# A change to a kernel

A Trainium2 kernel in raw Bass. Each change is traced through the code before it is run; then its result is given, and at the end why.

## The inputs

From the reference program:

~~~python
D_MODEL = 1024
BATCH = 1
SEQ = 1024
DEPTH = 1
DEC_BATCH = 8
DEC_SEQ = 1
PAST_LEN = 8192
PAGE_SIZE = 128
CONV_DIM = D_MODEL // 2
CONV_GROUPS = 8
CONV_WIDTH = 3
N_HEADS = 8
V_HEAD_DIM = (D_MODEL - CONV_DIM) // N_HEADS
QK_NOPE_DIM = 64
QK_ROPE_DIM = 32
Q_RANK = 384
KV_RANK = 256
MIX_DIM = CONV_DIM + N_HEADS * V_HEAD_DIM
IN_DIM = 3 * CONV_DIM + Q_RANK + KV_RANK + QK_ROPE_DIM
D_FF = -(-8 * D_MODEL // 768) * 256
ROPE_THETA = 10000.0
Q_BLOCK = 128
LN_EPS = 1e-5
RMS_EPS = 1e-6
ALPHA = (2 * DEPTH) ** 0.25
BETA = (8 * DEPTH) ** -0.25
SM_SCALE = (QK_NOPE_DIM + QK_ROPE_DIM) ** -0.5
NEG_INF = -1e30
kernel_name = 'hymba_conv_mla_deepnorm_adaln_step'
_drawn_inputs = setup_inputs
def setup_inputs(seed: int = 0) -> dict:
    key = jax.random.key(seed)
    ks = jax.random.split(key, 26)
    f32 = jnp.float32
    n_pages = PAST_LEN // PAGE_SIZE
    n_phys = (5 * DEC_BATCH * n_pages) // 4
    def nrm(k, shape, s):
        return jax.random.normal(k, shape, f32) * s
    page_table = jax.random.permutation(ks[5], n_phys)[:DEC_BATCH * n_pages].reshape(DEC_BATCH, n_pages).astype(jnp.int32)
    return {
        'x_prompt': nrm(ks[0], (BATCH, SEQ, D_MODEL), 1.0),
        'x_sample': nrm(ks[1], (DEC_BATCH, DEC_SEQ, D_MODEL), 1.0),
        'cache_latent': nrm(ks[2], (DEPTH, n_phys, PAGE_SIZE, KV_RANK), 1.0),
        'cache_k_rope': nrm(ks[3], (DEPTH, n_phys, PAGE_SIZE, QK_ROPE_DIM), 1.0),
        'state_conv': nrm(ks[4], (DEPTH, DEC_BATCH, CONV_WIDTH - 1, CONV_DIM), 1.0),
        'page_table': page_table,
        'c_prompt': nrm(ks[6], (BATCH, D_MODEL), 1.0),
        'c_sample': nrm(ks[7], (DEC_BATCH, D_MODEL), 1.0),
        'w_ada': nrm(ks[8], (DEPTH, D_MODEL, 6 * D_MODEL), 0.1 * D_MODEL ** -0.5),
        'b_ada': nrm(ks[9], (DEPTH, 6 * D_MODEL), 0.01),
        'w_in': nrm(ks[10], (DEPTH, D_MODEL, IN_DIM), D_MODEL ** -0.5),
        'conv_w': nrm(ks[11], (DEPTH, CONV_WIDTH, CONV_DIM), CONV_WIDTH ** -0.5),
        'g_q': 1.0 + nrm(ks[12], (DEPTH, Q_RANK), 0.02),
        'g_kv': 1.0 + nrm(ks[13], (DEPTH, KV_RANK), 0.02),
        'w_uq': nrm(ks[14], (DEPTH, Q_RANK, N_HEADS, QK_NOPE_DIM + QK_ROPE_DIM), Q_RANK ** -0.5),
        'w_uk': nrm(ks[15], (DEPTH, KV_RANK, N_HEADS, QK_NOPE_DIM), KV_RANK ** -0.5),
        'w_uv': nrm(ks[16], (DEPTH, KV_RANK, N_HEADS, V_HEAD_DIM), KV_RANK ** -0.5),
        'w_o': nrm(ks[17], (DEPTH, MIX_DIM, D_MODEL), BETA * MIX_DIM ** -0.5),
        'ln1_g': 1.0 + nrm(ks[18], (DEPTH, D_MODEL), 0.02),
        'ln1_b': nrm(ks[19], (DEPTH, D_MODEL), 0.01),
        'w_gate': nrm(ks[20], (DEPTH, D_MODEL, D_FF), D_MODEL ** -0.5),
        'w_up': nrm(ks[21], (DEPTH, D_MODEL, D_FF), D_MODEL ** -0.5),
        'w_down': nrm(ks[22], (DEPTH, D_FF, D_MODEL), BETA * D_FF ** -0.5),
        'ln2_g': 1.0 + nrm(ks[23], (DEPTH, D_MODEL), 0.02),
        'ln2_b': nrm(ks[24], (DEPTH, D_MODEL), 0.01),
    }
def setup_inputs(seed=0):
    import zlib
    import numpy as np
    out = dict(_drawn_inputs(seed))
    spreads = {}
    factors = {'cache_latent': 8.0,
     'cache_k_rope': 8.0,
     'g_q': 8.0,
     'g_kv': 2.703,
     'ln1_g': 2.79,
     'ln1_b': 5.432,
     'ln2_g': 2.904,
     'ln2_b': 5.696}
    for name, (base, spread) in spreads.items():
        noise = np.random.default_rng([zlib.crc32(name.encode()), seed]).standard_normal(out[name].shape)
        drawn = base * np.exp(spread * noise) if base else spread * noise
        out[name] = __import__('jax').numpy.asarray(drawn.astype(out[name].dtype))
    for name, factor in factors.items():
        out[name] = (out[name] * factor).astype(out[name].dtype)
    return out
~~~

## The kernel

This version passes the check below. Parts that the changes do not touch are left out, as marked.

~~~python
from contextlib import ExitStack
import concourse.bass as bass
from concourse import mybir
F32 = mybir.dt.float32
F32R = mybir.dt.float32r
I32 = mybir.dt.int32
U32 = mybir.dt.uint32
ALU = mybir.AluOpType
ACT = mybir.ActivationFunctionType
AX_X = mybir.AxisListType.X
P = 128
D = 1024
KD = D // P
SEQ = 1024
NS = 8
# ... lines 16 to 20 left out
QR, KVR = 384, 256
# ... lines 22 to 24 left out
PAST = 8192
NPG = PAST // PAGE
NAT = QR + KVR + ROPE
# ... lines 28 to 32 left out
class Order:
    def __init__(self, eng, sem, base=0):
        self.eng, self.sem, self.base, self.n = eng, sem, base, 0
# ... lines 36 to 39 left out
    def wait(self):
        self.eng.wait_ge(self.sem, self.base + self.n)
    def then(self, ins):
        self.mark(ins).wait()
def wait(eng, sem, value):
    if not isinstance(value, int) or value > 0:
        eng.wait_ge(sem, value)
class Core:
    def __init__(self, nc, ctx):
        self.nc, self.ctx = nc, ctx
        self.stage_sems = []
        self.ps = ctx.enter_context(nc.psum_tensor("ps", [P, 8, 512], F32))
        self.ident = self.sb("ident", [P, P])
        self.modT = self.sb("modT", [P, 6 * KD, NS + 1])
# ... lines 54 to 56 left out
    def sem(self, name):
        self.stage_sems.append(self.nc.alloc_semaphore(name=name))
        return self.stage_sems[-1]
# ... lines 60 to 65 left out
TOK = 16
NGR = NS * PAST // (P * TOK)
GPS = NGR // NS
# ... lines 69 to 81 stand in the diff
        def sb(name, shape, dt=F32):
            return scope.enter_context(nc.sbuf_tensor(name, shape, dt))
        sem = core.sem
        ps, ident, modT = core.ps, core.ident, core.modT
        ring = sb("ring", [P, RING, TOK * KVR])
        kraw = sb("kr_raw", [P, RING, TOK, ROPE])
# ... lines 88 to 98 left out
        o_all = sb("o_all", [P, 2, GPS, KVR + 1])
# ... lines 100 to 104 left out
        mod_part = sb("mod_part", [P, 2, 512])
        gather4 = sb("gather4", [P, NS + 1])
# ... lines 107 to 113 left out
        bT = sb("bT", [P, 6 * KD])
# ... lines 115 to 132 left out
        m4 = sb("m4", [P, 2, GPS])
        e4 = sb("e4", [P, 2, GPS])
        o_row = sb("o_row", [P, 2, OW])
        lat_s, kr_s, s_new, q32, zk, idx = S["lat_s"], S["kr_s"], S["s_new"], S["q32"], S["zk"], S["idx"]
        TILES_AT, PTURN, PO, SUM, MOD = range(4), 4, 5, 6, 7
# ... lines 138 to 144 stand in the diff
        ada_sum, mod_out, ident_ok, idx_ok = sem("ada_sum"), sem("mod_out"), S["ident_ok"], sem("idx_ok")
        act1, pe1, dve1, out1 = sem("act1"), sem("pe1"), sem("dve1"), sem("out1")
        dve1_order, kn_read = sem("dve1_order"), sem("kn_read")
# ... lines 148 to 154 left out
        w_ada = io["w_ada"][0].rearrange("(k p) n -> p k n", p=P)
# ... lines 156 to 158 left out
        A = {n: i + 1 for i, n in enumerate(["silu_c", "nat_part", "sq_q", "sq_kv", "root"])}
        E = {n: i + 1 for i, n in enumerate(["cT", "bxT", "wukT0", "wukT1", "wukT2", "wukT3", "proj_part", "proj",
                                             "cqT", "latT", "q", "qT", "q_lat", "q_blocks", "k_new"])}
        V = {n: i + 1 for i, n in enumerate(["bxT", "cT", "wukT", "uT", "mean", "cqn", "lat", "kr",
                                             "cqT", "latT", "q", "qT", "q_lat"])}
        SLOTS = NGR + 6
# ... lines 165 to 185 stand in the diff
                sp.dma_start(crow[0:NS, :], io["c_sample"]).then_inc(c_in, 16)
                sp.dma_start(crow[NS:NS + 1, :], io["c_prompt"]).then_inc(c_in, 16)
                sp.dma_start(brow[:], io["b_ada"].rearrange("l (m p) -> (l m) p", p=P)).then_inc(b_in, 16)
                def store(s):
                    if s == NS - 1:
                        sp.wait_ge(merged_last, 1)
                    else:
                        sp.wait_ge(merged, s + 1)
# ... lines 194 to 211 stand in the diff
                sp.wait_ge(o_free[1], 64 * (NS // 2))
            @block.gpsimd
            def _(pool):
                for g in range(PAGE // TOK):
                    pool.dma_start(S["pt"][g::PAGE // TOK, :].rearrange("q (s j) -> q s j", j=GPS),
                                   io["page_table"].rearrange("s (q j) -> q s j", j=GPS)).then_inc(S["pt_in"], 16)
                pool.iota(S["row"][:], [[0, 1]], base=0, channel_multiplier=1).then_inc(S["row_ok"], 1)
# ... lines 219 to 222 left out
                def join(s):
                    pool.wait_ge(e_out, s + 1)
                    pool.wait_ge(o_out, GPS * (s + 1))
                    acc = o_row[:, s % 2, 0:KVR + 1]
                    pool.tensor_scalar(acc, o_all[:, s % 2, 0], e4[:, s % 2, 0:1], None, ALU.mult).then_inc(merging, 1)
                    for f in range(1, GPS):
                        part = o_all[:, s % 2, f]
                        pool.tensor_scalar(part, part, e4[:, s % 2, f:f + 1], None, ALU.mult).then_inc(merging, 1)
                        pool.wait_ge(merging, (2 * GPS - 2) * s + 2 * f)
                        last = pool.tensor_tensor(acc, acc, part, ALU.add)
                        if f < GPS - 1:
# ... lines 234 to 240 stand in the diff
                        pool.wait_ge(weighed, g - RING + 1)
                    ap = idx[:, g:g + 1].bitcast(U32)
                    pool.indirect_dma_start(buffer("group", g), None, lat_rows_d,
                                            bass.IndirectOffsetOnAxis(ap=ap, axis=0),
                                            bounds_check=n_rows - 1).then_inc(lat_in[g % RING], 16)
                    pool.indirect_dma_start(kraw[:, g % RING].rearrange("p i d -> p (i d)"), None, kr_rows_d,
                                            bass.IndirectOffsetOnAxis(ap=ap, axis=0),
                                            bounds_check=n_rows - 1).then_inc(kraw_in[g % RING], 16)
                    if g % GPS == 3 and g > 2 * GPS:
                        join(g // GPS - 2)
                join(NS - 2)
            @block.scalar
            def _(act):
# ... lines 254 to 262 left out
                def row(n):
                    act.wait_ge(ada_sum, n + 1)
                    wait(act, ada_turned, n - 1)
                    act.activation(mod_part[:, n % 2], ps[:, mod_row(n), :], ACT.Copy).then_inc(row_out, 1)
                for n in range(FIRST):
                    row(n)
# ... lines 269 to 271 left out
                act.wait_ge(pe1, E["proj"])
                act.activation(sq[:], ps[0:NS, 3, 0:QR], ACT.Square, accum_out=stat[:, 0:1]).then_inc(act1, 1)
                act.wait_ge(act1, A["sq_q"])
# ... lines 275 to 280 stand in the diff
                        act.wait_ge(weighed, g + 1)
                        act.activation(o_all[:, g // GPS % 2, g % GPS, 0:KVR], ps[:, PO, 0:KVR], ACT.Copy).then_inc(o_out, 1)
                    if chunk_at(t) is not None:
                        row(chunk_at(t))
                    g = t - 2
                    if 0 <= g < NGR:
                        act.wait_ge(mx_out, g + 1)
                        wait(act, p_turned, g)
                        if g % GPS == 0:
                            wait(act, merged, g // GPS - 1)
                        act.activation(p_sb[:].rearrange("p i a n -> p a i n"),
                                       ps[:, SUM, :].rearrange("p (a i n) -> p a i n", a=4, i=4), ACT.Exp,
                                       bias=m4[:, g // GPS % 2, g % GPS:g % GPS + 1], scale=-1.0,
                                       accum_out=o_all[:, g // GPS % 2, g % GPS, KVR:]).then_inc(exp_out, 1)
                    if t % GPS == 3 and t > GPS:
                        s = t // GPS - 1
# ... lines 297 to 300 left out
                    for half in range(2):
                        g = t - 1
                        if 0 <= g < NGR:
# ... lines 304 to 307 left out
                        if half == 0 and 0 <= g < NGR:
# ... lines 309 to 316 left out
            def _(pe):
# ... lines 318 to 329 left out
                for b in range(4):
                    for j in range(4):
                        h, k = 2 * b + j // 2, j % 2
                        last = pe.transpose(ps[0:NOPE, 4 + b, j * P:(j + 1) * P], w_uk[:, k, h * NOPE:(h + 1) * NOPE], ident[:])
# ... lines 334 to 352 stand in the diff
                        pe.wait_ge(gather_set, 1)
                    for m in range(4):
                        last = pe.matmul(ps[:, bank, m * 9:m * 9 + 9], mod_part[:, n % 2, m * P:(m + 1) * P], gather4[:],
                                         start=True, stop=True)
                    last.then_inc(ada_turned, 1)
                for n in range(FIRST):
                    modulate(n)
                    if n:
                        turn_mod(n - 1)
                turn_mod(FIRST - 1)
                pe.wait_ge(wn_in, 16)
                pe.wait_ge(dve1, V["uT"])
# ... lines 365 to 368 left out
                    at = 32 * (k % 4)
                    last = pe.matmul(ps[at:at + 32, 4, 0:NAT - QR], uT[:, k, :], w_nat[:, k, QR:], start=k < 4, stop=k >= 4)
                last.then_inc(pe1, 1)
# ... lines 372 to 377 stand in the diff
                last.then_inc(pe1, 1)
                pe.wait_ge(dve1, V["kr"])
                for k in range(KV):
                    last = pe.transpose(ps[:, 4, k * NS:(k + 1) * NS], lat_s[:, k * P:(k + 1) * P], ident[0:NS, 0:NS])
                last.then_inc(pe1, 1)
                pe.wait_ge(wq_in, 16)
                pe.wait_ge(dve1, V["cqT"])
                for k in range(KQ):
                    for b in range(2):
# ... lines 387 to 392 stand in the diff
                last.then_inc(pe1, 1)
                pe.wait_ge(dve1, V["qT"])
                for k in range(KV):
# ... lines 396 to 399 left out
                pe.wait_ge(dve1, V["q_lat"])
                for b in range(4):
                    last = pe.matmul(ps[:, 2, b * P:(b + 1) * P], q_pick[:, b, :], q_lat[:], start=True, stop=True)
                last.then_inc(pe1, 1)
# ... lines 404 to 409 stand in the diff
                    wait(pe, s_out, 2 * g)
                    for half in range(2):
                        for a in TILES_AT:
                            rows = slice(32 * a, 32 * a + 32)
                            for c in range(4):
                                b = 4 * half + c
                                pe.matmul(ps[32 * c:32 * c + 32, a, :], q32[rows, s, b, :], latT[rows, g % 2, :, b, :],
                                          start=half == 0, stop=False)
                    for a in TILES_AT:
                        rows = slice(32 * a, 32 * a + 32)
                        k_rope = krT[rows, g % 2].rearrange("p i n -> p (i n)")
                        for c in range(4):
                            at = slice(c * P, (c + 1) * P)
# ... lines 423 to 447 left out
                for t in range(NGR + 3):
                    if 0 <= t - 3:
                        weigh(t - 3)
                    if chunk_at(t) is not None:
                        modulate(chunk_at(t))
                    if 0 <= t - 2 < NGR:
                        add_up(t - 2)
                    if 0 <= t - 1 < NGR:
                        score(t - 1)
                    if chunk_at(t) is not None:
                        turn_mod(chunk_at(t))
                    if 0 <= t - 2 < NGR:
                        turn_p(t - 2)
            @block.vector
            def _(dve):
# ... lines 463 to 469 left out
                order.mark(dve.tensor_scalar(S["row"][:], S["row"][:], PAGE // TOK - 1, None, ALU.bitwise_and))
                order.then(dve.tensor_scalar(S["idx"][:], S["pt"][:], PAGE // TOK, None, ALU.mult))
                dve.tensor_tensor(S["idx"][:], S["idx"][:], S["row"][:].to_broadcast([P, NGR]), ALU.add).then_inc(idx_ok, 1)
                dve.wait_ge(ident_ok, 2)
                order.mark(dve.tensor_tensor(gather4[:], ident[:, 0:9], ident[:, 32:41], ALU.add))
                order.then(dve.tensor_tensor(gather_half[:], ident[:, 64:73], ident[:, 96:105], ALU.add))
                dve.tensor_tensor(gather4[:], gather4[:], gather_half[:], ALU.add).then_inc(gather_set, 1)
                dve.wait_ge(pe1, E["bxT"])
                order.mark(dve.tensor_copy(bT[:], ps[:, 3, 128:176]))
                dve.tensor_copy(xT[:].rearrange("p k s -> p (k s)"), ps[:, 3, 256:320]).then_inc(dve1, 1)
                dve.wait_ge(padded, 2)
                dve.tensor_copy(cT[:, :, 0:NS + 1], ps[:, 0, 0:72].rearrange("p (k s) -> p k s", s=9)).then_inc(dve1, 1)
# ... lines 482 to 484 left out
                last.then_inc(dve1, 1)
                order.mark(dve.tensor_copy(q_pick[:].rearrange("p b (a d) -> p b a d", a=4),
                                           ident[:].rearrange("p (b d) -> p b d", b=4).unsqueeze(2).to_broadcast([P, 4, 4, 32])))
                order.mark(dve.tensor_tensor(minus[:], ident[:, 0:32], ident[:, 32:64], ALU.add))
                order.then(dve.tensor_tensor(minus_half[:], ident[:, 64:96], ident[:, 96:128], ALU.add))
                order.then(dve.scalar_tensor_tensor(minus[:], minus[:], -1.0, minus_half[:], ALU.mult, ALU.subtract))
                dve.memset(pT[:], 0.0).then_inc(pT_clear, 1)
                for b in range(2):
# ... lines 493 to 499 stand in the diff
                    mod(n)
                dve.wait_ge(mod_out, FIRST)
                order.then(dve.tensor_scalar(modT[:, KD:2 * KD], modT[:, KD:2 * KD], 1.0, None, ALU.add))
                dve.wait_ge(dve1, V["bxT"])
                order.then(dve.tensor_tensor(xT[:], xT[:], modT[:, KD:2 * KD, 0:NS], ALU.mult))
                dve.tensor_tensor(uT[:, :, 0:NS], xT[:], modT[:, 0:KD, 0:NS], ALU.add).then_inc(dve1, 1)
                dve.wait_ge(act1, A["sq_kv"])
                dve.wait_ge(small_in, 48)
                order.mark(dve.tensor_scalar(stat[:, 2:3], stat[:, 0:1], 1.0 / QR, RMS_EPS, ALU.mult, ALU.add))
                dve.tensor_scalar(stat[:, 3:4], stat[:, 1:2], 1.0 / KVR, RMS_EPS, ALU.mult, ALU.add).then_inc(dve1, 1)
                dve.wait_ge(act1, A["root"])
                order.then(dve.reciprocal(stat[:, 4:6], stat[:, 4:6]))
                dve.scalar_tensor_tensor(cqn[:], ps[0:NS, 3, 0:QR], stat[:, 4:5], g_q[:], ALU.mult, ALU.mult).then_inc(dve1, 1)
                dve.scalar_tensor_tensor(lat_s[:], ps[0:NS, 4, 0:KVR], stat[:, 5:6], g_kv[:], ALU.mult, ALU.mult).then_inc(dve1, 1)
# ... lines 514 to 519 left out
                order.mark(dve.tensor_tensor(kr_s[:, 0:16], t1[:, 0], t2[:, 0], ALU.subtract))
                dve.tensor_tensor(kr_s[:, 16:32], t1[:, 1], t2[:, 1], ALU.add).then_inc(dve1, 1)
                dve.wait_ge(dve1, V["kr"])
                order.wait()
                dve.wait_ge(pe1, E["cqT"])
                dve.tensor_copy(cqT[:].rearrange("p k s -> p (k s)"), ps[:, 5, 0:KQ * NS]).then_inc(dve1, 1)
                dve.wait_ge(pe1, E["latT"])
                dve.tensor_copy(new_latT[:].rearrange("p k s -> p (k s)"), ps[:, 4, 0:KV * NS]).then_inc(dve1, 1)
# ... lines 528 to 533 left out
                cosb, sinb = (x.unsqueeze(1).to_broadcast([NS, H, 16]) for x in (cos, sin))
# ... lines 535 to 539 left out
                dve.tensor_tensor(q[:, :, NOPE + 16:], t1[:], t2[:], ALU.add).then_inc(dve1, 1)
                dve.wait_ge(dve1, V["q"])
                dve.wait_ge(pe1, E["qT"])
                dve.tensor_copy(qT[:].rearrange("p h s -> p (h s)"), ps[0:HD, 5, 0:H * NS]).then_inc(dve1, 1)
# ... lines 544 to 547 left out
                dve.tensor_copy(q_lat[:], ps[:, 6, 0:P]).then_inc(dve1, 1)
                dve.wait_ge(pe1, E["q_blocks"])
                for k in range(KV):
                    src = ps[:, 2, :].rearrange("p (b k h s) -> p k s b h", b=4, k=KV, h=H)[:, k]
# ... lines 552 to 557 stand in the diff
                                  rows_of(g)[:, at].rearrange("p i d -> p (i d)"))
                for t in range(SLOTS):
                    if t < NGR:
                        dve.wait_ge(lat_in[t % RING], 16 * (t // RING + 1))
# ... lines 562 to 565 left out
                    if 0 <= g < NGR:
                        dve.wait_ge(summed, g + 1)
                        if g % GPS == 0:
                            wait(dve, e_out, g // GPS - 1)
                        dve.tensor_reduce(m4[:, g // GPS % 2, g % GPS:g % GPS + 1], ps[:, SUM, :], AX_X, ALU.min).then_inc(mx_out, 1)
                    if t < NGR:
                        turn_rows(t, 2)
                        turn_rows(t, 3)
                        dve.wait_ge(kraw_in[t % RING], 16 * (t // RING + 1))
                        dve.transpose(krT[:, t % 2].rearrange("p i n -> p (i n)"),
                                      kraw[:, t % RING].rearrange("p i d -> p (i d)")).then_inc(turned, 1)
                    if chunk_at(t) is not None:
                        mod(chunk_at(t))
                    if t == 1:
                        order.mark(dve.tensor_copy(kn[:, :, 0:NOPE], ps[0:NS, MOD, :].rearrange("p (h d) -> p h d", d=NOPE)))
                        order.then(dve.tensor_copy(kn[:, :, NOPE:], kr_s[:].unsqueeze(1).to_broadcast([NS, H, ROPE])))
                        order.then(dve.tensor_tensor(prod, q[:], kn, ALU.mult))
                        dve.tensor_reduce(s_new[:], prod, AX_X, ALU.add).then_inc(kn_read, 1)
                    if t % GPS == 2 and t > GPS:
                        s = t // GPS - 1
# ... lines 586 to 592 stand in the diff
                step = Order(dve, last_order)
                dve.wait_ge(e_out, NS)
                dve.wait_ge(o_out, NGR)
                step.then(dve.tensor_scalar(final, parts[:, 0], e4[:, (NS - 1) % 2, 0:1], None, ALU.mult))
                for f in range(1, GPS):
                    last = dve.scalar_tensor_tensor(final, parts[:, f], e4[:, (NS - 1) % 2, f:f + 1], final, ALU.mult, ALU.add)
                    if f < GPS - 1:
                        step.then(last)
                last.then_inc(merged_last, 1)
class DecodeJoin:
    def __init__(self, core, scope, S):
        self.core, self.lat_s, self.s_new, self.last_stored = core, S["lat_s"], S["s_new"], S["last_stored"]
# ... lines 605 to 614 left out
    def fetch(self, eng, io):
        eng.wait_ge(self.last_stored, 64)
        for s in range(NS):
            eng.dma_start(self.rows[s * H:(s + 1) * H], io["o_scratch"][s].rearrange("f h w -> h f w")).then_inc(self.rows_in, 16)
        for h in range(H):
            eng.dma_start(self.lat_rows[h::H, :], self.lat_s[:]).then_inc(self.rows_in, 16)
            eng.dma_start(self.s_rows[h::H, :], self.s_new[:, h:h + 1]).then_inc(self.rows_in, 16)
    def weigh(self, dve):
# ... lines 623 to 632 left out
        for f in range(PARTS):
            order.then(dve.scalar_tensor_tensor(fin[:], self.rows[:, f, 0:KVR + 1], e_all[:, f:f + 1], fin[:], ALU.mult, ALU.add))
# ... lines 635 to 639 left out
    def turn(self, pe, bank):
        pe.wait_ge(self.normed, 1)
        for k in range(KV):
            last = pe.transpose(self.core.ps[:, bank, k * 64:(k + 1) * 64], self.fin[:, k * P:(k + 1) * P],
                                self.core.ident[0:64, 0:64])
        last.then_inc(self.turned, 1)
    def copy_turned(self, dve, bank):
        dve.wait_ge(self.turned, 1)
        dve.tensor_copy(self.oT[:].rearrange("p k s h -> p (k s h)"), self.core.ps[:, bank, 0:KV * 64]).then_inc(self.oT_out, 1)
    def value(self, pe, bank):
        pe.wait_ge(self.oT_out, 1)
        for h in range(H):
            for k in range(KV):
                last = pe.matmul(self.core.ps[0:VD, bank, h * NS:(h + 1) * NS], self.w_uv[:, k, h * VD:(h + 1) * VD],
                                 self.oT[:, k, :, h], start=k == 0, stop=k == KV - 1)
        last.then_inc(self.valued, 1)
    def copy_values(self, dve, bank):
        dve.wait_ge(self.valued, 1)
        for odd in range(2):
            src = self.core.ps[0:VD, bank, 0:H * NS].rearrange("p (k o s) -> p k o s", o=2, s=NS)[:, :, odd, :]
# ... lines 660 to 662 left out
def phase_input(core, io, M):
    nc = core.nc
    ps, ident, modT, U, Mc = core.ps, core.ident, core.modT, M["U"], M["Mc"]
    sem = core.sem
    NT = SEQ // P
    HALF = KD // 2
    with ExitStack() as scope:
# ... lines 670 to 675 left out
        first = over(("x_nat", [P, 2, D], F32), ("wn_raw", [P, 2, NAT], F32), ("u32", [P, 512], F32))
        (w_uv,) = over(("w_uv_s", [P, KV, H * VD], F32))
        whl_odd, raw = over(("wc_odd", [P, 2, KD, P], F32R), ("wc_raw", [P, 2, HALF, P], F32))
        x_nat, wn_raw, u32 = first
# ... lines 680 to 701 left out
        stored = [sem("nb_stored0"), sem("nb_stored1")]
# ... lines 703 to 719 left out
        def wait_read(eng, u):
            n, c = u // 3, u % 3
            if n % 3 < 2:
                eng.wait_ge(read, 6 * (n // 3) + 3 * (n % 3) + c + 1)
            else:
                eng.wait_ge(gated, 3 * (n // 3) + c + 1)
        with nc.Block() as block:
            @block.sync
            def _(sp):
# ... lines 729 to 757 left out
                for t in range(NT):
                    sp.wait_ge(normed, t + 1)
                    sp.dma_start(lat_d[t], cn[:, t % 2, QR:QR + KVR]).then_inc(stored[t % 2], 16)
                    sp.dma_start(kr_d[t], cn[:, t % 2, QR + KVR:]).then_inc(stored[t % 2], 16)
# ... lines 762 to 771 left out
                for s in stored:
                    sp.wait_ge(s, 16 * NT)
            @block.tensor
            def _(pe):
# ... lines 776 to 794 left out
                def project(t):
                    pe.wait_ge(u_lo, 2 * t + 2)
                    wait(pe, normed, t - 1)
                    for b, at in ((0, slice(0, QR)), (1, slice(QR, NAT))):
# ... lines 799 to 846 left out
            def token_cols(t):
                return slice(t * P, (t + 1) * P)
            @block.scalar
            def _(act):
# ... lines 851 to 898 left out
                for n in range(NC):
# ... lines 900 to 902 left out
                    if n == 0:
                        for s in stored:
                            act.wait_ge(s, 16 * NT)
                    if n % 3 == 0:
                        for c, (t0, tn) in enumerate(CH):
# ... lines 908 to 911 left out
                    if n % 3 == 2:
                        for c, (t0, tn) in enumerate(CH):
# ... lines 914 to 924 left out
            def _(dve):
                order = Order(dve, order_s)
                usorder = Order(dve, us_order)
                def modulate(t, h):
                    n = 2 * t + h
                    x = ps[:, XB + h, :].rearrange("p (k n) -> p k n", n=P)
                    at = u32[:].rearrange("p (k n) -> p k n", n=P)
                    scale, shift = (modT[:, f * KD + 4 * h:f * KD + 4 * h + 4, NS:NS + 1].to_broadcast([P, 4, P]) for f in (1, 0))
                    dve.wait_ge(x_turned, n + 1)
                    wait(dve, u_lo, n)
                    dve.tensor_tensor(at, x, scale, ALU.mult).then_inc(x_scaled, 1)
                    dve.wait_ge(x_scaled, n + 1)
                    dve.tensor_tensor(at, at, shift, ALU.add).then_inc(x_32, 1)
# ... lines 938 to 955 left out
                modulate(0, 0)
                low_w(0)
                modulate(0, 1)
# ... lines 959 to 976 left out
                for t in range(NT):
# ... lines 978 to 983 left out
                    dve.tensor_scalar(st[:, 3:4], st[:, 1:2], 1.0 / KVR, RMS_EPS, ALU.mult, ALU.add).then_inc(mean, 1)
                    order.mark(dve.tensor_copy(kin[:], ps[:, b + 1, KVR:KVR + ROPE]))
                    if t >= 2:
                        dve.wait_ge(turned, t - 1)
                        dve.wait_ge(stored[t % 2], 32 * (t // 2))
# ... lines 989 to 1048 left out
def phase_prompt_attention(core, io, M):
    nc = core.nc
    ps, ident = core.ps, core.ident
    sem = core.sem
    cqT, latT, krT, Ma = M["cqT"], M["latT"], M["krT"], M["Ma"]
    NT = SEQ // P
    SLOT3 = 3
    with ExitStack() as scope:
# ... lines 1057 to 1060 left out
        V = sb("V", [P, SLOT3, NT, P], F32R)
# ... lines 1062 to 1112 left out
        def count(item):
            kind, i, c, bank = item
# ... lines 1115 to 1117 left out
        with nc.Block() as block:
# ... lines 1119 to 1142 left out
            def _(pool):
# ... lines 1144 to 1149 left out
                def rotary(item):
                    kind, g, c, bank = item
                    tok = slice(c * 512, (c + 1) * 512)
                    pool.wait_ge(r_out, count(item))
                    pool.tensor_tensor(r1[NOPE:HD], r1[NOPE:HD], r2[NOPE:HD], ALU.add).then_inc(r_sum, 1)
# ... lines 1155 to 1169 left out
            def _(act):
# ... lines 1171 to 1180 left out
                def item_hi(item):
                    kind, i, c, bank = item
                    act.wait_ge(proj, INDEX[item] + 1)
                    tok = slice(c * 512, (c + 1) * 512)
                    if kind == "q":
                        act.activation(QT[0:NOPE, 0, tok], ps[0:NOPE, bank, :], ACT.Copy, scale=-SM).then_inc(q_hi, 1)
# ... lines 1187 to 1195 left out
                def rotary_hi(item):
                    kind, g, c, bank = item
# ... lines 1198 to 1249 left out
            def _(pe):
                last_in = {}
                def project(item):
                    kind, i, c, bank = item
# ... lines 1254 to 1342 left out
            def _(dve):
# ... lines 1344 to 1350 left out
                def item_lo(item):
                    kind, i, c, bank = item
                    tok = slice(c * 512, (c + 1) * 512)
                    if kind == "q":
# ... lines 1355 to 1358 left out
                        dve.tensor_tensor(r2[NOPE:HD], ps[HD:P, bank, :], trig[HD:P, tok], ALU.mult).then_inc(r_out, 1)
# ... lines 1360 to 1388 left out
                def out(k):
# ... lines 1390 to 1392 left out
                    dve.tensor_tensor(o_sum, ps[0:VD, OUT, 0:2 * P], o_low, ALU.add).then_inc(o_summed, 1)
# ... lines 1394 to 1428 left out
class Norm:
    def __init__(self, core, sb, name, x_rows, g, b, banks, buffers, pool_cols):
        self.core, self.banks, self.x_rows = core, banks, x_rows
# ... lines 1432 to 1435 left out
        self.g = sb(name + "_g", [P, D])
# ... lines 1437 to 1446 left out
    def load_gb(self, eng):
        eng.dma_start(self.g[:], self.g_d.partition_broadcast(P)).then_inc(self.gb_in, 16)
        eng.dma_start(self.b[:], self.b_d.partition_broadcast(P)).then_inc(self.gb_in, 16)
    def load_x(self, eng, t):
        rows = TILES[t][1]
        wait(eng, self.summed, t - self.nb + 1)
        eng.dma_start(self.x[0:rows, t % self.nb], self.x_rows(t)).then_inc(self.x_in[t % self.nb], 16)
# ... lines 1454 to 1461 left out
    def stats(self, dve, t, freed=None):
# ... lines 1463 to 1469 left out
        dve.scalar_tensor_tensor(y, self.x[0:rows, s], ALPHA,
                                 self.core.ps[0:rows, b:b + 2, :].rearrange("p b n -> p (b n)"),
                                 ALU.mult, ALU.add).then_inc(self.summed, 1)
# ... lines 1473 to 1479 left out
        dve.tensor_scalar(mv[:, 2:3], mv[:, 1:2], LN_EPS, None, ALU.add).then_inc(self.var, 1)
# ... lines 1481 to 1495 left out
    def sum(self, dve, t, freed):
# ... lines 1497 to 1501 left out
        dve.scalar_tensor_tensor(self.y[0:rows, s], self.x[0:rows, s], ALPHA,
                                 self.core.ps[0:rows, b:b + 2, :].rearrange("p b n -> p (b n)"),
                                 ALU.mult, ALU.add).then_inc(self.summed, 1)
    def moments(self, dve, t):
# ... lines 1506 to 1514 left out
        dve.tensor_scalar(mv[:, 2:3], mv[:, 1:2], LN_EPS, None, ALU.add).then_inc(self.var, 1)
    def affine(self, eng, t, on_pool, cols=None, first=0):
# ... lines 1517 to 1520 left out
        if t == first:
            eng.wait_ge(self.gb_in, 32)
        eng.wait_ge(self.normed, t + 1)
        eng.tensor_tensor(y, y, self.g[0:rows, cols], ALU.mult).then_inc(scaled, 1)
        eng.wait_ge(scaled, t - first + 1)
        eng.tensor_tensor(y, y, self.b[0:rows, cols], ALU.add).then_inc(done, 1)
    def wait_done(self, eng, t):
        eng.wait_ge(self.done, t + 1)
        if self.pool_cols < D:
            eng.wait_ge(self.done_dve, t + 1)
def phase_output_ffn(core, io, M):
    nc = core.nc
    ps, ident, modT = core.ps, core.ident, core.modT
    sem = core.sem
# ... lines 1535 to 1537 left out
    with ExitStack() as outer:
# ... lines 1539 to 1574 left out
        z_gated, zs_gated, stored = sem("z2_gated"), sem("z2_gated_s"), [sem(f"y_stored{j}") for j in range(3)]
# ... lines 1576 to 1599 left out
        def freed(dve, t):
            if t >= 3:
                dve.wait_ge(stored[t % 3], 16 * (t // 3))
        with nc.Block() as block:
            @block.sync
            def _(sp):
# ... lines 1606 to 1652 left out
                for t in range(9):
# ... lines 1654 to 1657 left out
                    sp.dma_start(dst, norm.y[0:rows, t % 3]).then_inc(stored[t % 3], 16)
                    if t + 3 < 9:
                        norm.load_x(sp, t + 3)
                for j in range(3):
                    sp.wait_ge(stored[j], 48)
# ... lines 1663 to 1805 left out
            def _(act):
# ... lines 1807 to 1848 left out
                def gate_z(c):
                    t0, tn = CH[c]
                    n = min(tn, SEQ - t0)
                    for m in range(KD):
                        act.wait_ge(added, LAST * 24 + 8 * c + m + 1)
                        act.activation(acc[:, m, t0:t0 + n], acc[:, m, t0:t0 + n], ACT.Copy,
                                       scale=modT[:, 5 * KD + m, NS:NS + 1]).then_inc(z_gated, 1)
# ... lines 1856 to 1861 left out
                for c, (t0, tn) in enumerate(CH):
                    for m in range(KD):
# ... lines 1864 to 1872 left out
                        act.activation(y_at(c)[:, m, 0:now], ps[:, n % 2, 0:now], ACT.Copy,
                                       scale=modT[:, 2 * KD + m, NS:NS + 1]).then_inc(gated, 1)
# ... lines 1875 to 1923 left out
            def _(dve):
                order, order_u = Order(dve, us_order), Order(dve, u_order)
                def event(what, t):
# ... lines 1927 to 1929 left out
                    elif t < 8:
                        for h in range(2):
                            dve.wait_ge(back, 2 * t + h + 1)
                            order_u.then(dve.tensor_tensor(four(t, h), four(t, h), factor(4, h), ALU.mult))
                            dve.tensor_tensor(four(t, h), four(t, h), factor(3, h), ALU.add).then_inc(u_32, 1)
# ... lines 1935 to 1965 left out
                def add(base, q):
# ... lines 1967 to 1971 left out
                    dve.tensor_tensor(at, ps[:, 4 + q % 4, 0:tn], at, ALU.add).then_inc(added, 1)
# ... lines 1973 to 2044 left out
                dve.tensor_tensor(acc[:, :, SEQ:], acc[:, :, SEQ:], modT[:, 5 * KD:, 0:NS], ALU.mult).then_inc(zs_gated, 1)
# ... lines 2046 to 2052 left out
def build(nc, io):
    with ExitStack() as ctx:
        core = Core(nc, ctx)
        io["o_scratch"] = nc.dram_tensor("o_scratch", [NS, PARTS, H, OW], F32, kind="Internal").ap()
        new_token = dict(lat_s=core.sb("lat_s", [NS, KVR]), s_new=core.sb("s_new", [NS, H]),
                         last_stored=core.lasting_sem("last_stored"))
        decode_scope = ExitStack()
        with decode_scope:
            def sb(name, shape, dt=F32):
                return decode_scope.enter_context(nc.sbuf_tensor(name, shape, dt))
            S = dict(new_token, kr_s=sb("kr_s", [NS, ROPE]),
# ... lines 2064 to 2069 left out
def prompt(core, io, new_token):
# ... lines 2071 to 2074 left out
    M = dict(Mc=Mc, Ma=Ma, Xh=(Mc, Ma), X=lambda hl, k: (Mc, Ma)[k // KC][:, hl, k % KC, :],
# ... lines 2076 to 2078 left out
    with ExitStack() as scope:
# ... lines 2080 to 2082 left out
        with ExitStack() as inner:
            M["U"] = inner.enter_context(nc.sbuf_tensor("U", [P, 2, KD, TT], F32R))
            M["stateT"] = inner.enter_context(nc.sbuf_tensor("stateT", [P, KC, NS, 2], F32))
            M["convT"] = inner.enter_context(nc.sbuf_tensor("convT", [P, KC, 3], F32))
# ... lines 2087 to 2115 left out
    arrays, io = {}, {}
    for name, a in given.items():
        arrays[f"in_{name}"] = a
        io[name] = nc.dram_tensor(f"in_{name}", a.shape, mybir.dt.from_np(a.dtype), kind="ExternalInput").ap()
    for name, shape in _OUTS:
        io[name] = nc.dram_tensor(f"out_{name}", shape, F32, kind="ExternalOutput").ap()
# ... lines 2122 to 2124 left out
~~~

## The check

Each version is built for the chip and then run in the instruction-level simulator with its race detector on. The run must end, and the outputs must be finite and agree with the reference within bounds. A version can fail by a data race, a semaphore race, a deadlock, NaN or inf, wrong values, a read of memory that it has not written, or a refusal by the build. The simulator fills memory that was never written with NaN and refuses most reads of bytes that still belong to an earlier tile.

## Change 1, to the kernel above

~~~diff
--- before.py
+++ after.py
@@ -69,13 +69,12 @@
 PARTS = 4
 OW = KVR + 2
 RING = 6
-FIRST, LATER = 4, 8
-LOADS = [("chunk", n) for n in range(FIRST)]
-for _g in range(NGR):
-    LOADS.append(("group", _g))
-    if _g % 3 == 2 and _g // 3 < LATER:
-        LOADS.append(("chunk", FIRST + _g // 3))
-PLACE = {item: u for u, item in enumerate(LOADS)}
+FIRST, IN_CHAIN, LATER = 4, 3, 5
+CHUNKS = FIRST + IN_CHAIN + LATER
+SLOT_OF = {("chunk", n): n if n < RING else 1 for n in range(CHUNKS)}
+GROUP_SLOTS = [0, 2, 3, 4, 5, 1]
+SLOT_OF.update({("group", g): GROUP_SLOTS[g % RING] for g in range(NGR)})
+IN_SLOT = [[item for kind in ("chunk", "group") for item in SLOT_OF if item[0] == kind and SLOT_OF[item] == r] for r in range(RING)]
 def phase_sample(core, io, S):
     nc = core.nc
     with ExitStack() as scope:
@@ -138,7 +137,7 @@
         c_in, b_in, x_in, wn_in, wq_in, small_in = (sem(n) for n in (
             "c_in", "b_in", "x_in", "w_nat_in", "w_uq_in", "small_in"))
         wk_in = sem("w_uk_in")
-        ada_in = [sem(f"ada_in{j}") for j in range(FIRST)]
+        ada_in = [sem(f"ada_in{j}") for j in range(RING)]
         lat_in = [sem(f"lat_in{j}") for j in range(RING)]
         kraw_in = [sem(f"kraw_in{j}") for j in range(RING)]
         row_out, ada_turned, padded, gather_set = sem("row_out"), sem("ada_turned"), sem("padded"), sem("gather_set")
@@ -165,21 +164,24 @@
         def row_of(s):
             return o_row[:, s % 2]
         def buffer(kind, n):
-            return ring[:, PLACE[kind, n] % RING]
+            return ring[:, SLOT_OF[kind, n]]
         def chunk(n):
             return buffer("chunk", n).rearrange("p (k c) -> p k c", c=512)
         def rows_of(g):
             return buffer("group", g).rearrange("p (i d) -> p i d", d=KVR)
         def wait_free(eng, kind, n):
-            u = PLACE[kind, n]
-            if u >= RING:
-                used, m = LOADS[u - RING]
+            held = IN_SLOT[SLOT_OF[kind, n]]
+            at = held.index((kind, n))
+            if at:
+                used, m = held[at - 1]
                 eng.wait_ge(ada_sum if used == "chunk" else weighed, m + 1)
+        def wait_chunk(eng, n):
+            eng.wait_ge(ada_in[SLOT_OF["chunk", n]], 16 * (IN_SLOT[SLOT_OF["chunk", n]].index(("chunk", n)) + 1))
         def chunk_at(t):
-            n = FIRST + (t - 5) // 3
-            return n if t >= 5 and t % 3 == 2 and n < FIRST + LATER else None
+            n = FIRST + IN_CHAIN + t - 2
+            return n if t >= 2 and n < CHUNKS else None
         def mod_row(n):
-            return 1 + n % 2 if n < FIRST else MOD
+            return 1 + n % 2 if n < FIRST + IN_CHAIN else MOD
         with nc.Block() as block:
             @block.sync
             def _(sp):
@@ -194,18 +196,13 @@
                     stored_at = S["last_stored"] if s == NS - 1 else o_free[s % 2]
                     for j in range(PARTS):
                         sp.dma_start(io["o_scratch"][s, j], row_of(s)[32 * j:32 * j + H, :]).then_inc(stored_at, 16)
-                stored = 0
-                for n in range(FIRST + LATER):
-                    while n >= FIRST and 3 * (n - FIRST) + 1 > GPS * stored + 9:
-                        store(stored)
-                        stored += 1
-                    if n == FIRST:
-                        sp.wait_ge(dve1, V["kr"])
-                        sp.dma_start(io["new_latent_sample"].rearrange("l b s r -> (l b s) r"), lat_s[:]).then_inc(out1, 16)
-                        sp.dma_start(io["new_k_rope_sample"].rearrange("l b s r -> (l b s) r"), kr_s[:]).then_inc(out1, 16)
+                for n in range(CHUNKS):
                     wait_free(sp, "chunk", n)
-                    sp.dma_start(chunk(n), w_ada[:, :, n * 512:(n + 1) * 512]).then_inc(ada_in[n % FIRST], 16)
-                for s in range(stored, NS):
+                    sp.dma_start(chunk(n), w_ada[:, :, n * 512:(n + 1) * 512]).then_inc(ada_in[SLOT_OF["chunk", n]], 16)
+                sp.wait_ge(dve1, V["kr"])
+                sp.dma_start(io["new_latent_sample"].rearrange("l b s r -> (l b s) r"), lat_s[:]).then_inc(out1, 16)
+                sp.dma_start(io["new_k_rope_sample"].rearrange("l b s r -> (l b s) r"), kr_s[:]).then_inc(out1, 16)
+                for s in range(NS):
                     store(s)
                 sp.wait_ge(out1, 32)
                 sp.wait_ge(o_free[0], 64 * (NS // 2 + 1))
@@ -234,7 +231,7 @@
                             last.then_inc(merging, 1)
                     last.then_inc(merged, 1)
                 pool.wait_ge(idx_ok, 1)
-                pool.wait_ge(ada_in[2], 16)
+                wait_chunk(pool, FIRST)
                 for g in range(NGR):
                     wait_free(pool, "group", g)
                     if g >= RING:
@@ -275,6 +272,8 @@
                 act.activation(sq[:, 0:KVR], ps[0:NS, 4, 0:KVR], ACT.Square, accum_out=stat[:, 1:2]).then_inc(act1, 1)
                 act.wait_ge(dve1, V["mean"])
                 act.activation(stat[:, 4:6], stat[:, 2:4], ACT.Sqrt).then_inc(act1, 1)
+                for n in range(FIRST, FIRST + IN_CHAIN):
+                    row(n)
                 for t in range(SLOTS):
                     g = t - 3
                     if 0 <= g < NGR:
@@ -334,19 +333,19 @@
                     last.then_inc(pe1, 1)
                 pe.wait_ge(dve1, V["cT"])
                 def modulate(n):
-                    pe.wait_ge(ada_in[n % FIRST], 16 * (n // FIRST + 1))
-                    if n < FIRST:
+                    wait_chunk(pe, n)
+                    if n < FIRST + IN_CHAIN:
                         wait(pe, row_out, n - 1)
                     else:
                         pe.wait_ge(mod_out, n)
-                    if n == FIRST:
+                    if n == FIRST + IN_CHAIN:
                         pe.wait_ge(kn_read, 1)
                     for k in range(KD):
                         at = 32 * (k % 4)
                         last = pe.matmul(ps[at:at + 32, mod_row(n), :], cT[:, k, :], chunk(n)[:, k, :], start=k < 4, stop=k >= 4)
                     last.then_inc(ada_sum, 1)
                 def turn_mod(n):
-                    bank = 0 if n < FIRST else MOD
+                    bank = 0 if n < FIRST + IN_CHAIN else MOD
                     pe.wait_ge(row_out, n + 1)
                     wait(pe, mod_out, n)
                     if n == 0:
@@ -372,6 +371,8 @@
                 pe.wait_ge(act1, A["nat_part"])
                 pe.matmul(ps[0:NS, 3, 0:QR], gather4[:, 0:NS], nat_part[:, 0:QR], start=True, stop=True)
                 pe.matmul(ps[0:NS, 4, 0:NAT - QR], gather4[:, 0:NS], nat_part[:, QR:], start=True, stop=True).then_inc(pe1, 1)
+                modulate(FIRST)
+                modulate(FIRST + 1)
                 pe.wait_ge(dve1, V["cqn"])
                 for k in range(KQ):
                     last = pe.transpose(ps[:, 5, k * NS:(k + 1) * NS], cqn[:, k * P:(k + 1) * P], ident[0:NS, 0:NS])
@@ -387,6 +388,7 @@
                         last = pe.matmul(ps[32 * b:32 * b + NS, 6, 0:384], cqT[:, k, :], w_uq[:, k, b * 384:(b + 1) * 384],
                                          start=k == 0, stop=k == KQ - 1)
                 last.then_inc(pe1, 1)
+                modulate(FIRST + 2)
                 pe.wait_ge(dve1, V["q"])
                 for h in range(H):
                     last = pe.transpose(ps[0:HD, 5, h * NS:(h + 1) * NS], q[:, h, :], ident[0:NS, 0:NS])
@@ -404,6 +406,8 @@
                 for k in range(KV):
                     last = pe.matmul(ps[0:NS, MOD, :], new_latT[:, k, :], w_uk[:, k, :], start=k == 0, stop=k == KV - 1)
                 last.then_inc(pe1, 1)
+                for n in range(FIRST, FIRST + IN_CHAIN):
+                    turn_mod(n)
                 def score(g):
                     s = g // GPS
                     pe.wait_ge(turned, g + 1)
@@ -493,7 +497,7 @@
                     dve.memset(o_row[:, b], 0.0).then_inc(o_free[b], 64)
                 def mod(n):
                     dve.wait_ge(ada_turned, n + 1)
-                    bank = 0 if n < FIRST else MOD
+                    bank = 0 if n < FIRST + IN_CHAIN else MOD
                     dve.tensor_tensor(modT[:, n * 4:n * 4 + 4, :], ps[:, bank, 0:36].rearrange("p (m c) -> p m c", c=9),
                                       bT[:, n * 4:n * 4 + 4].unsqueeze(2).to_broadcast([P, 4, 9]), ALU.add).then_inc(mod_out, 1)
                 for n in range(FIRST):
@@ -552,6 +556,8 @@
                     order.mark(dve.tensor_copy(q32[:, :, 4 * k:4 * k + 4, 0:H], src))
                 order.wait()
                 dve.wait_ge(pe1, E["k_new"])
+                for n in range(FIRST, FIRST + IN_CHAIN):
+                    mod(n)
                 def turn_rows(g, c):
                     at = slice(4 * c, 4 * c + 4)
                     dve.transpose(latT[:, g % 2, at].rearrange("p i b n -> p (i b n)"),
@@ -586,7 +592,7 @@
                         dve.wait_ge(o_free[s % 2], 64 * (s // 2 + 1))
                         dve.wait_ge(mx_out, GPS * (s + 1))
                         dve.tensor_reduce(o_row[:, s % 2, KVR + 1:], m4[:, s % 2], AX_X, ALU.min).then_inc(top_out, 1)
-                dve.wait_ge(mod_out, FIRST + LATER)
+                dve.wait_ge(mod_out, CHUNKS)
                 order.mark(dve.tensor_scalar(modT[:, 2 * KD:3 * KD], modT[:, 2 * KD:3 * KD], 1.0, None, ALU.add))
                 order.then(dve.tensor_scalar(modT[:, 4 * KD:], modT[:, 4 * KD:], 1.0, None, ALU.add))
                 final, parts = row_of(NS - 1)[:, 0:KVR + 1], o_all[:, (NS - 1) % 2]
~~~

### Trace

1. Hunks in order.
 - Constants: `FIRST, IN_CHAIN, LATER = 4, 3, 5` and `CHUNKS` = 12. A fixed slot map, `SLOT_OF` and `IN_SLOT`, replaces `LOADS` and `PLACE`.
 - `ada_in`: six semaphores, one per ring slot.
 - Helpers: `buffer`, `wait_free`, new `wait_chunk`, `chunk_at` (now t from 2), and `mod_row` (banks 1 and 2 for n < 7).
 - SP: all chunk loads first, then the two new-token stores, then every `store(s)`.
 - Pool: its start gate becomes `wait_chunk(pool, FIRST)`.
 - ACT: rows 4, 5 and 6 after the root.
 - PE: new waits in `modulate`; `modulate(4)`, `modulate(5)` and `modulate(6)` inside the projection chain; `turn_mod` 4 to 6 before the loop.
 - DVE: `mod` 4 to 6 after `k_new`; the final wait becomes `CHUNKS`.

2. Slot map. NGR = 8*8192/(128*16) = 32 and GPS = 4. Chunks 0 to 5 take slots 0 to 5, and chunks 6 to 11 all take slot 1. Groups 0 to 5 take slots 0, 2, 3, 4, 5, 1. So `IN_SLOT[1]` is chunk 1, chunks 6 to 11, then groups 5, 11, 17 and so on. `IN_SLOT[0]` is chunk 0, then groups 0, 6 and so on. Every chunk and group has exactly one slot, and the ring keeps its size.

3. Are the chunk counts right? Chunk 6 is index 1 in slot 1, so `wait_chunk` asks 32; chunk 11 is index 6, so it asks 112. Chunk 6 loads after `ada_sum` 2, and chunk 7 after `ada_sum` 7. Each load in slot 1 waits for the matmuls of the chunk before it, and those matmuls waited for that chunk's full count. Two loads in flight never share one `ada_in`, which closes the count question.

4. Group reuse: group 0 waits `ada_sum` 1, group 1 waits 3, group 2 waits 4, group 3 waits 5, group 4 waits 6. Group 6 follows group 0 in slot 0 and waits `weighed` 1. Latent readiness stays on `lat_in[g % RING]`, and each residue maps to one slot, so that indexing is consistent. Group 5 follows chunk 11 and waits `ada_sum` 12. That value needs a closer look below.

5. Chain part, can rows 4 to 6 stall? `modulate(4)` waits `row_out` 3 and `modulate(5)` waits 4, both given by the first four rows. `modulate(6)` waits `row_out` 5, which is `row(4)`. ACT reaches `row(4)` after `V["mean"]`, and it asks `ada_sum` 5 and `ada_turned` 3. `row(6)` asks `ada_turned` 5. `turn_mod(4)` supplies it, needing `row_out` 5 and `mod_out` 4. `turn_mod(5)` then needs `mod_out` 5 from `mod(4)`, which DVE issues after `k_new`. The chain moves and leaves `mod_out` at 7.

6. Do the chain's banks collide? `modulate(4)` and `modulate(6)` write bank 1, `modulate(5)` bank 2. Bank 2 was last read by `row(3)`, covered by `row_out` 4, and bank 1 by `row(2)`, covered by 3. For the second write of bank 1, `row_out` 5 covers `row(4)`. The next writer of bank 2 is q_blocks: `pe.matmul(ps[:, 2, b * P:(b + 1) * P], ...)`, after `V["q_lat"]`. Is `row(5)`'s ACT read of bank 2 finished then? That needs `row_out` 6. PE has only waited for 5 in `modulate(6)`, and its first printed wait for 6 is in `turn_mod(5)`, after q_blocks. The DVE values q and q_lat do not depend on `row(5)` in the printed lines. So this read and this write lack a printed order. In time, `row(5)` can run once chunk 5 is summed, while PE must still load and sum chunk 6 and pass the q chain, so overlap is only possible. The Trainium skill's PSUM page says an engine pair on one bank and quadrant must be semaphore-guarded. This stands as a possible fault. The waits between `qT` and `q_lat` are partly left out.

7. Bank 0: `turn_mod` 4 to 6 writes it and `mod` 4 to 6 reads it. Before overwriting it, `score(0)` waits `turned` 1, produced by DVE instructions issued after `mod(6)`. On that queue, which the skill calls strict FIFO, the transposes follow the read; this settles the bank adequately for the forecast.

8. Loop chunks: `chunk_at(2)` = 7, then t = 3, 4, 5, 6 give 8, 9, 10, 11; t = 7 gives 12, which is None. At t = 2, PE `modulate(7)` waits `mod_out` 7 and `kn_read` 1. DVE gives `kn_read` at t = 1, and 7 is already there. DVE `mod(7)` brings `mod_out` to 8. At t = 3, `modulate(8)` waits 8 and `mod(8)` brings 9.

9. Do ACT and PE agree in one trip? ACT calls `row(chunk_at(t))` after evacuating o for g = t - 3. PE does `weigh(t - 3)`, `modulate`, and later `turn_mod`. At t = 3, ACT waits `weighed` 1, then `ada_sum` 9, in the same order as PE gives them. No knot here.

10. Middle trip t = 5, with group 5. DVE enters t = 5 with `dve.wait_ge(lat_in[t % RING], 16 * (t // RING + 1))`, that is `lat_in[5]` at 16. Only the group 5 load brings it to 16. Pool holds that load at `wait_free(pool, "group", 5)`, that is `ada_sum` 12 by step 4.

11. Who makes `ada_sum` 12? Each `modulate` adds one, so the twelfth is `modulate(11)`, at PE t = 6. It takes the else branch, `pe.wait_ge(mod_out, n)` with n = 11. Who makes `mod_out` 11? Four from the first mods, three from the chain, then `mod(7)`, `mod(8)`, `mod(9)` at DVE t = 2, 3, 4 reach 10. The eleventh is `mod(10)` at DVE t = 5, where `mod(chunk_at(t))` stands below the `lat_in` wait of step 10.

12. Close the loop: DVE t = 5 waits for group 5. Group 5 waits for `modulate(11)`. `modulate(11)` waits for `mod(10)`. `mod(10)` sits behind DVE's wait. Can DVE pass early? Group 5 has its own first-use count on `lat_in[5]`, so no earlier load gives it. Can Pool pass early? The last chunk before ("group", 5) in slot 1 is ("chunk", 11), so the value is exactly 12. No printed increment breaks the cycle, whatever the DMA timing.

13. The old placement interleaved chunks every third group, so no single group waited for all later chunks. The concentration in slot 1 creates this cycle.

14. SP: stores now come after all chunk loads. Chunk 11 loads after `ada_sum` 11, from `modulate(10)` at PE t = 5, which needs `mod_out` 10 from DVE t = 4. That is reachable. The first store would need only `merged` 1, and merging starts later, so SP adds no earlier block.

15. Weighing. The cycle of step 12 is certain on every schedule. The bank 2 pair of step 6 is reached earlier in the program but depends on `row(5)` being late, and a detector that judges purely by semaphore order could name it first. No new operand, shape or space problem appears. The forecast is a hang: DVE on `lat_in[5]`, Pool on `ada_sum` 12 and PE on `mod_out` 11, with the bank 2 race as the second candidate.

Verdict before the run: it deadlocks (chance of passing: 3 in 100).

### Result

The version failed with a data race.

~~~text
PsumBankConflict: PSUM bank conflict (core 0): PE WRITE(ps) and the earlier Activation READ(ps) both use PSUM bank 2, partitions 0-31, and nothing orders them: the earlier instruction is Activation instruction #19 and engine PE is only synchronized with Activation instructions through #18.
Prior Instruction I-506 : ACT Activation wait:S[ada_turned]>=4 out=[dt.float32@mod_part_set+512:[[1024, 128], [1, 512]]] in=[dt.float32@ps_set+1024:[[4096, 128], [1, 512]], 0, 1, 0] func=ActivationFunctionType.Copy  update:S[row_out]++1
Current Instruction I-1193 :  PE Matmult wait:S[dve1]>=13 out=[dt.float32@ps_set+1024:[[4096, 128], [1, 128]]] in=[dt.float32@q_lat_set:[[128, 128], [1, 128]], dt.float32@q_pick_set:[[512, 128], [1, 128]]] start_tensor_calc=True stop_tensor_calc=True tile_size=(128, 128) tile_position=(0, 0) 
~~~

## Trying a fix

Step 6 found it: I-506, Activation #19, is `row(5)` reading bank 2. I-1193 is q_blocks, and PE knows only #18, `row(4)`. PE needs `row_out` 6 there. The cycle of steps 10 to 12 also needs chunks 10 and 11 moved behind groups 0 and 1.

~~~diff
--- before.py
+++ after.py
@@ -72,8 +72,10 @@
 FIRST, IN_CHAIN, LATER = 4, 3, 5
 CHUNKS = FIRST + IN_CHAIN + LATER
-SLOT_OF = {("chunk", n): n if n < RING else 1 for n in range(CHUNKS)}
+SLOT_OF = {("chunk", n): n if n < RING else 1 for n in range(CHUNKS - 2)}
 GROUP_SLOTS = [0, 2, 3, 4, 5, 1]
-SLOT_OF.update({("group", g): GROUP_SLOTS[g % RING] for g in range(NGR)})
-IN_SLOT = [[item for kind in ("chunk", "group") for item in SLOT_OF if item[0] == kind and SLOT_OF[item] == r] for r in range(RING)]
+SLOT_OF.update({("group", g): GROUP_SLOTS[g % RING] for g in range(2)})
+SLOT_OF.update({("chunk", CHUNKS - 2 + j): GROUP_SLOTS[j] for j in range(2)})
+SLOT_OF.update({("group", g): GROUP_SLOTS[g % RING] for g in range(2, NGR)})
+IN_SLOT = [[item for item in SLOT_OF if SLOT_OF[item] == r] for r in range(RING)]
 def phase_sample(core, io, S):
     nc = core.nc
@@ -177,5 +179,7 @@
                 eng.wait_ge(ada_sum if used == "chunk" else weighed, m + 1)
         def wait_chunk(eng, n):
-            eng.wait_ge(ada_in[SLOT_OF["chunk", n]], 16 * (IN_SLOT[SLOT_OF["chunk", n]].index(("chunk", n)) + 1))
+            r = SLOT_OF["chunk", n]
+            chunks = [m for used, m in IN_SLOT[r] if used == "chunk"]
+            eng.wait_ge(ada_in[r], 16 * (chunks.index(n) + 1))
         def chunk_at(t):
             n = FIRST + IN_CHAIN + t - 2
@@ -401,4 +405,5 @@
                 last.then_inc(pe1, 1)
                 pe.wait_ge(dve1, V["q_lat"])
+                pe.wait_ge(row_out, FIRST + 2)
                 for b in range(4):
                     last = pe.matmul(ps[:, 2, b * P:(b + 1) * P], q_pick[:, b, :], q_lat[:], start=True, stop=True)
~~~

`row(5)` needs only `ada_sum` 6 and `ada_turned` 4, so the new PE wait ends and orders bank 2. Chunks 10 and 11 load after `weighed` 1 and 2. Group 5 then asks `ada_sum` 10, group 6 asks 11 and group 7 asks 12, each supplied a trip before DVE needs it. `wait_chunk` counts only chunks, giving 32 for both. The ring keeps its size. The left-out waits of `weigh` and `add_up` are the main remaining risk. Chance of passing: 85 in 100.

The patched version passed the check.

The pass confirms the two repairs together; neither ran alone, nor on a chip, so the cycle rests on the trace. The `row_out` wait gives q_blocks the missing order, a cure. The forecast's "needs only" is false: `row(5)` also stands behind `V["mean"]` and `row(4)`. Given up: groups 6 and 7 now wait `ada_sum` 11 and 12, where change 1 had them wait `weighed` 1 and 2. SP's two new-token stores stood behind the load of chunk 11 in change 1 already.

## Why change 1 failed

In the kernel before the change, the last ACT row in bank 2 was `row(3)`, and `turn_mod(3)` covered it with `row_out` 4. The Trainium skill's PSUM page gives the rule: two engines on one bank and quadrant need a semaphore between them. A chip would be harmed if the accesses overlapped, by a collision error and wrong reads.

The trace in hindsight. Step 6 found the exact pair, then wrote "overlap is only possible", arguing from how long chunk 6 takes. Step 15 ranked it second. The check has a race detector, and a missing order fails whatever the timing: `row_out` 5 against 6 was already counted, and q_blocks precedes the slot loop. The race was as certain as the hang and came first.

The cycle in steps 10 to 12 recounts correctly: `lat_in[5]`, `ada_sum` 12, `mod_out` 11. The first run stopped before it, so no run showed it. The patched version lacks it: group 5 follows chunk 9 in slot 1 and waits `ada_sum` 10, which `modulate(9)` gives at PE t = 4.

Step 13 is false as worded: under the old `LOADS`, group 29 (place 41) waited for chunk 11 (place 35), harmlessly late.

To carry over. When a change gives a PSUM bank new users ahead of an existing writer on another engine in the same quadrant, compare the semaphore value of the bank's last reader with the highest value the writer's engine has awaited. A shortfall, even of one, is a race for the detector whatever the likely timing, unless a wait on another semaphore, or waits through another engine, supply the order, and it ranks by its place in the program.
